# A change to a kernel

A Trainium2 kernel in raw Bass. Each change is traced through the code before it is run; then its result is given, and at the end why.

## The inputs

From the reference program:

~~~python
D_MODEL = 1024
BATCH = 1
SEQ = 512
DEPTH = 2
CHUNK = 64
N_META = 16
N_MIXERS = 2
D_FF = 4 * D_MODEL
EPS = 1e-6
M_HEADS = 8
M_DQK = D_MODEL // (2 * M_HEADS)
M_DV = D_MODEL // M_HEADS
M_QK = M_HEADS * M_DQK
M_V = M_HEADS * M_DV
M_IN = 2 * M_QK + 2 * M_V + 2 * M_HEADS
M_CHUNK = 64
A_HEADS = 8
A_DH = D_MODEL // (2 * A_HEADS)
A_DV = 2 * A_DH
Q_BLOCK = 128
SUBLN_EPS = 1e-5
N_MLSTM = (DEPTH + 1) // 2
N_DIFF = DEPTH // 2
kernel_name = "hybrid_mlstm_diffattn_stream_encoder"
_drawn_inputs = setup_inputs
def setup_inputs(seed: int = 0) -> dict:
    key = jax.random.key(seed)
    ks = jax.random.split(key, 16)
    nrm = jax.random.normal
    f32 = jnp.float32
    x = nrm(ks[0], (BATCH, SEQ, D_MODEL), f32)
    meta_tokens = nrm(ks[1], (N_META, D_MODEL), f32)
    norm_gains = 1.0 + 0.02 * nrm(ks[2], (DEPTH, 2, D_MODEL), f32)
    mlstm_w_in = nrm(ks[3], (N_MLSTM, D_MODEL, M_IN), f32) * D_MODEL ** -0.5
    ig_bias = 0.1 * nrm(ks[4], (N_MLSTM, M_HEADS), f32)
    fg_bias = jnp.linspace(3.0, 6.0, M_HEADS, dtype=f32)[None, :] + 0.1 * nrm(ks[5], (N_MLSTM, M_HEADS), f32)
    mlstm_b_gate = jnp.concatenate([ig_bias, fg_bias], axis=-1)
    mlstm_head_gain = 1.0 + 0.02 * nrm(ks[6], (N_MLSTM, M_V), f32)
    mlstm_w_out = nrm(ks[7], (N_MLSTM, M_V, D_MODEL), f32) * M_V ** -0.5
    diff_w_in = nrm(ks[8], (N_DIFF, D_MODEL, 3 * D_MODEL), f32) * D_MODEL ** -0.5
    diff_lambda = 0.1 * nrm(ks[9], (N_DIFF, 4, A_DH), f32)
    diff_head_gain = 1.0 + 0.02 * nrm(ks[10], (N_DIFF, A_HEADS * A_DV), f32)
    diff_w_out = nrm(ks[11], (N_DIFF, A_HEADS * A_DV, D_MODEL), f32) * (A_HEADS * A_DV) ** -0.5
    mlp_w_up = nrm(ks[12], (DEPTH, D_MODEL, D_FF), f32) * D_MODEL ** -0.5
    mlp_w_down = nrm(ks[13], (DEPTH, D_FF, D_MODEL), f32) * D_FF ** -0.5
    final_gain = 1.0 + 0.02 * nrm(ks[14], (D_MODEL,), f32)
    return {"x": x, "meta_tokens": meta_tokens, "norm_gains": norm_gains,
            "mlstm_w_in": mlstm_w_in, "mlstm_b_gate": mlstm_b_gate,
            "mlstm_head_gain": mlstm_head_gain, "mlstm_w_out": mlstm_w_out,
            "diff_w_in": diff_w_in, "diff_lambda": diff_lambda,
            "diff_head_gain": diff_head_gain, "diff_w_out": diff_w_out,
            "mlp_w_up": mlp_w_up, "mlp_w_down": mlp_w_down, "final_gain": final_gain}
def setup_inputs(seed=0):
    import zlib
    import numpy as np
    out = dict(_drawn_inputs(seed))
    spreads = {}
    factors = {'mlstm_head_gain': 5.08, 'diff_lambda': 8.0, 'diff_head_gain': 7.245, 'final_gain': 2.853}
    for name, (base, spread) in spreads.items():
        noise = np.random.default_rng([zlib.crc32(name.encode()), seed]).standard_normal(out[name].shape)
        drawn = base * np.exp(spread * noise) if base else spread * noise
        out[name] = __import__('jax').numpy.asarray(drawn.astype(out[name].dtype))
    for name, factor in factors.items():
        out[name] = (out[name] * factor).astype(out[name].dtype)
    return out
~~~

## The kernel

This version passes the check below. Parts that the changes do not touch are left out, as marked.

~~~python
from contextlib import ExitStack
import math
import concourse.bass as bass
from concourse import mybir
ALU = mybir.AluOpType
ACT = mybir.ActivationFunctionType
AX = mybir.AxisListType
F32 = mybir.dt.float32
F32R = mybir.dt.float32r
BF16 = mybir.dt.bfloat16
ds = bass.ds
P = 128
D = 1024
NMETA = 16
X = 512
T = NMETA + X
HALF = T // 2
CB = D // P
FF = 4096
GROUPS = FF // D
HEADS = 8
DQK = 64
GATE_COL = 3072
FG_ROW = 32
EPS = 1e-6
SUBLN_EPS = 1e-5
LAMBDA_INIT = 0.8 - 0.6 * math.exp(-0.3)
NEG = -1e30
SCORE_SCALE = DQK ** -0.5
NM_MAX = 28.0
RING = 4
RAW = 2
AHEAD = 2
MISSED = [(7, 6), (14, 12)]
CAME = [(0, 0, 0), (9, 9, 8)]
U_IN0, U_OUT0, U_MLP0 = 0, 24, 32
U_IN1, U_OUT1, U_MLP1 = 96, 120, 128
U_END = 192
ALL = [(0, HALF), (HALF, HALF)]
SEQ = [(NMETA, X)]
B_SUM = 6
B_S0, B_ND = 2, 6
QSPLIT = 256
PIECES = [(0, 0, 256, B_S0, 0), (1, 128, 256, B_S0, 256),
# ... lines 45 to 47 left out
DCOL = [sum(q[2] - q[1] for q in PIECES[:n]) for n in range(len(PIECES) + 1)]
DW = DCOL[-1]
D_FULL = DCOL[-2]
P_BANKS = [(B_S0, 384, 0), (B_S0 + 1, 416, 384), (B_S0 + 2, 272, 800), (B_S0 + 3, 272, 1072)]
P_CUTS = [(0, 800), (800, D_FULL), (D_FULL, DW)]
DIAG = [(DCOL[0], 128), (DCOL[1], 128), (DCOL[5], 128), (DCOL[3], 128), (DCOL[6], 16)]
B_SC, B_TR1, B_PV1 = (2, 4), 6, 7
LAST_BANKS = [0, 1, 2, 3, 0, 1, 0, 1]
OUT_BANKS = [(4, 5), (6, 7), (2, 3), (1, 0)]
# ... lines 57 to 59 left out
def wait(eng, sem, value):
    if not isinstance(value, int) or value > 0:
        eng.wait_ge(sem, value)
def heads_loop(eng, lead, step, tail=1):
    pairs = (HEADS - 1 - lead) // 2
    for h in range(-lead, 1):
        step(h, h % 2, h // 2)
    with eng.Fori(0, pairs) as i:
        step(i * 2 + 1, 1, i)
        step(i * 2 + 2, 0, i + 1)
    for h in range(2 * pairs + 1, HEADS + tail):
        step(h, h % 2, h // 2)
def exists(h):
    return not isinstance(h, int) or 0 <= h < HEADS
def program(nc, a, out):
    with ExitStack() as ctx:
        cursor = [(nc.sbuf_base + 63) // 64 * 64]
        limit = nc.sbuf_usable_end
        def place(name, shape, dt, where, end):
            size = 2 if dt == BF16 else 4
            for n in shape[1:]:
                size *= n
            size = (size + 31) // 32 * 32
            assert where[0] + size <= end, (name, where[0] + size - end)
            t = nc.alloc_sbuf_tensor_at(name, shape, dt, offset=where[0])
            where[0] += size
            return t
        def new(name, shape, dt=F32):
            return place(name, shape, dt, cursor, limit)
# ... lines 89 to 156 left out
        vth1 = [place(f"vth1{par}", [P, 4, P], F32R, w0, limit) for par in range(2)]
        vtl1 = [place(f"vtl1{par}", [P, 4, P], F32R, w0, limit) for par in range(2)]
        vmeta = [place(f"vmeta{par}", [96, P], F32R, w0, limit) for par in range(2)]
# ... lines 160 to 162 left out
        att_meta = place("att_meta", [96, X], F32R, w0, limit)
# ... lines 164 to 174 left out
        ps = ctx.enter_context(nc.psum_tensor("ps", [P, 8, 512], F32))
        gate_rows = nc.dram_tensor("gate_rows", [2 * HEADS, T], F32).ap()
        def sem(name):
            return ctx.enter_context(nc.semaphore(name))
        def sems(names):
            return [sem(n) for n in names.split()]
        raw_in = [sem(f"raw_in{i}") for i in range(RAW)]
        mrow_in = [sem(f"mrow_in{i}") for i in range(2)]
        nrow_in = [sem(f"nrow_in{i}") for i in range(2)]
        small_in, gains_in, more_in, meta_come, lamv_in, m_sent, nm_sent, out_sent = sems("small_in gains_in more_in meta_come lamv_in m_sent nm_sent out_sent")
        ones_made, consts, ident_made, gain_t, gain_rd, gw_zero, gwh_done, gw_ready = sems(
            "ones_made consts ident_made gain_t gain_rd gw_zero gwh_done gw_ready")
        x_t, hx_rd, meta_t0, hm_rd = sems("x_t hx_rd meta_t0 hm_rd")
        split_hi, split_lo, unit_done, evac = sems("split_hi split_lo unit_done evac")
        h_ready, yh_done, y_ready, sq_done, acc_done, sum_done, ln_done, rb_ready = sems(
            "h_ready yh_done y_ready sq_done acc_done sum_done ln_done rb_ready")
        relu_done, sqa_done, ah_done, a_ready = sems("relu_done sqa_done ah_done a_ready")
        gate_mm, gate_dve, gate_act, u_t, ucol_rd = sems("gate_mm gate_dve gate_act u_t ucol_rd")
        sq_hi, sq_lo, sq_hi1, sq_lo1 = sems("sq_hi sq_lo sq_hi1 sq_lo1")
        p_done, ph_done, vh_done, vl_done = sems("p_done ph_done vh_done vl_done")
        stack_hi, stack_lo, v_t, dpre, dexp, dready, emn_done = sems(
            "stack_hi stack_lo v_t dpre dexp dready emn_done")
        s_done, p_ready, pv_done, den_done, num_rd, den_sq, x_rd, ssq_done, t_rd = sems(
            "s_done p_ready pv_done den_done num_rd den_sq x_rd ssq_done t_rd")
        lsig, w_done, hln_done, e_done, rs_rd, z_mul, zh_rd, z_ready = sems(
            "lsig w_done hln_done e_done rs_rd z_mul zh_rd z_ready")
        x_in = [sem(f"x_in{i}") for i in range(4)]
        unit_in = [sem(f"unit_in{i}") for i in range(3)]
        half_in = sem("half_in")
        qhi_done, qlo_done, khi_done, klo_done, v_t1, vt_rd1, meta_t, meta_rd = sems(
            "qhi_done qlo_done khi_done klo_done v_t1 vt_rd1 meta_t meta_rd")
        pv_done1, pv_rd1, ssq_done1, hln_done1, rs_rd1, z_mul1, zh_rd1 = sems(
            "pv_done1 pv_rd1 ssq_done1 hln_done1 rs_rd1 z_mul1 zh_rd1")
        sc_done = [sem(f"sc_done{c}") for c in range(2)]
        max_done = [sem(f"max_done{c}") for c in range(2)]
        exp_done = [sem(f"exp_done{c}") for c in range(2)]
        rden_rd, e1_rd, attn_rd, at_t, at_rd, atl_rd = sems("rden_rd e1_rd attn_rd at_t at_rd atl_rd")
        mask_base, mask_half, mask_made, qm_done, vtl_rd1, metal_rd = sems(
            "mask_base mask_half mask_made qm_done vtl_rd1 metal_rd")
        lam_dve, lam_act = sems("lam_dve lam_act")
        hg_done, fsum, fln, frs, fmul_act, fmul_dve = sems("hg_done fsum fln frs fmul_act fmul_dve")
        out_t = [sem(f"out_t{i}") for i in range(2)]
        w_in0, w_in1 = a["mlstm_w_in"][0], a["diff_w_in"][0]
        w_out0, w_out1 = a["mlstm_w_out"][0], a["diff_w_out"][0]
        def columns(w, c0, n):
            return w.rearrange("(k p) m -> p k m", p=P)[:, :, ds(c0, n)]
        def halves(t):
            return t.rearrange("p (s n) -> p s n", s=2)
        def banks(u, spans):
            b = 2 * (u % 2)
            return ps[:, b:b + 2, 0:HALF] if len(spans) == 2 else ps[:, u % 4, 0:X]
        def tokens(t, spans):
            return halves(t) if len(spans) == 2 else t[:, NMETA:T]
# ... lines 228 to 230 left out
            def load_x(j):
                sp.dma_start(xin[:, :, 256 * j:256 * j + 256],
                             a["x"][0].rearrange("(i p) d -> p i d", p=P)[:, :, 256 * j:256 * j + 256]).then_inc(x_in[j], 16)
# ... lines 234 to 239 left out
            def load(slot, src, split=None):
                if split is not None:
                    sp.wait_ge(split_lo, split)
                sp.dma_start(raw[:, slot, :, :], src).then_inc(raw_in[slot], 16)
            def load_unit(slot, src, split):
                sp.wait_ge(split_lo, split)
                sp.dma_start(raw[:, slot // 2, :, P * (slot % 2):P * (slot % 2) + P], src).then_inc(unit_in[slot], 16)
            def load_halves(w, c0, c1):
                sp.dma_start(raw[:, 0, :, 0:DQK], columns(w, c0, DQK)).then_inc(unit_in[0], 16)
                sp.dma_start(raw[:, 0, :, DQK:P], columns(w, c1, DQK)).then_inc(half_in, 16)
            def head0(h, split):
                for j in range(3):
                    if split is not None:
                        sp.wait_ge(split_lo, split + j)
                    elif j > 0:
                        load_x(j + 1)
                    if j == 0:
                        load_halves(w_in0, h * DQK, h * DQK + D // 2)
                    else:
                        sp.dma_start(raw[:, j // 2, :, P * (j % 2):P * (j % 2) + P],
                                     columns(w_in0, h * P + D * j, P)).then_inc(unit_in[j], 16)
            def out_weights(w, base):
                if base == U_OUT0:
                    sp.wait_ge(split_lo, base - 2)
                    load_halves(w, 0, DQK)
                else:
                    load_unit(0, columns(w, 0, P), base - 2)
                load_unit(1, columns(w, P, P), base - 1)
                load(1, columns(w, 256, 256), base)
                for j in range(2):
                    load(j, columns(w, 512 + 256 * j, 256), base + 4 + 2 * j - 2)
            def mlp(layer, base):
                up = a["mlp_w_up"][layer]
                down = a["mlp_w_down"][layer].rearrange("(g k p) m -> g p k m", k=CB, p=P)
                with sp.Fori(0, GROUPS) as g:
                    for j in range(4):
                        load(j % 2, columns(up, g * D + 256 * j, 256), g * 16 + (base + 2 * j - 2))
                    for j in range(4):
                        src = down[ds(g, 1), :, :, 256 * j:256 * j + 256].rearrange("g p k m -> p (g k) m")
                        load(j % 2, src, g * 16 + (base + 8 + 2 * j - 2))
# ... lines 280 to 295 left out
        def _(pool):
# ... lines 297 to 319 left out
            def m_row(n, p):
                pool.dma_start(mbc[p][:, :], gate_rows[ds(n, 1), :].broadcast_to([P, T])).then_inc(mrow_in[p], 16)
            def nm_row(n, p):
                pool.dma_start(nmbc[p][:, :], gate_rows[ds(n + HEADS, 1), :].broadcast_to([P, T])).then_inc(nrow_in[p], 16)
# ... lines 324 to 342 left out
            nc.gpsimd.memset(qmask[0:64, :], NEG)
            nc.gpsimd.memset(kmask[0:64, :], 1.0).then_inc(mask_base, 1)
            for par in range(2):
                nc.gpsimd.memset(vmeta[par][:, :].bitcast(F32), 0.0).then_inc(mask_made, 1)
            pool.wait_ge(mask_base, 1)
            nc.gpsimd.affine_select(out=qmask[0:64, :], in_=qmask[0:64, :], compare_op=ALU.is_ge, fill=0.0, base=0,
                                    pattern=[[1, X]], channel_multiplier=-P)
            nc.gpsimd.affine_select(out=kmask[0:64, :], in_=kmask[0:64, :], compare_op=ALU.is_ge, fill=0.0,
                                    base=-NMETA - 64, pattern=[[1, T]], channel_multiplier=-P).then_inc(mask_base, 1)
            pool.wait_ge(mask_base, 2)
            nc.gpsimd.affine_select(out=qmask[0:64, :], in_=qmask[0:64, :], compare_op=ALU.is_ge, fill=0.0, base=63,
                                    pattern=[[-1, X]], channel_multiplier=P)
            nc.gpsimd.affine_select(out=kmask[0:64, :], in_=kmask[0:64, :], compare_op=ALU.is_ge, fill=0.0,
                                    base=NMETA + P - 1, pattern=[[-1, T]], channel_multiplier=P).then_inc(mask_base, 1)
            pool.wait_ge(mask_half, 1)
            for par in (1, 0):
                if par == 0:
                    pool.wait_ge(unit_done, U_IN1)
                for c in range(2):
                    b1 = 64 - 64 * c
                    nc.gpsimd.tensor_copy(qm[par][c][b1:b1 + 64, :], qmask[b1:b1 + 64, :]).then_inc(mask_made, 1)
                    nc.gpsimd.tensor_copy(khm[par][c][b1:b1 + 64, :], kmask[b1:b1 + 64, :]).then_inc(mask_made, 1)
            pool.wait_ge(mask_made, 10)
            nc.gpsimd.memset(att_meta[:, :].bitcast(F32), 0.0).then_inc(mask_made, 1)
            with pool.Fori(0, HEADS) as i:
                pool.wait_ge(sq_hi1, i + 1)
# ... lines 369 to 371 left out
        def _(act):
            def copy(o, i, scale=1.0):
                return nc.scalar.activation(o, i, ACT.Copy, scale=scale)
            def split(u, k, layer):
                if isinstance(u, int) and u >= U_END:
                    return
                if k % 2 == 0:
                    missed = 16 * MISSED[layer][k // 2]
                    act.wait_ge(raw_in[k // 2], (u - k) * 4 + (16 - missed))
                wait(act, unit_done, u - RING + 1)
                copy(wh[:, k, :, :], raw[:, k // 2, :, P * (k % 2):P * (k % 2) + P]).then_inc(split_hi, 1)
            def split_unit(u, j, layer, head):
                act.wait_ge(unit_in[j], head * 16 + (CAME[layer][j] + 1) * 16)
                if layer == 0 and j == 0:
                    act.wait_ge(half_in, head * 16 + 16)
                wait(act, unit_done, u - 2)
                copy(wh[:, j, :, :], raw[:, j // 2, :, P * (j % 2):P * (j % 2) + P]).then_inc(split_hi, 1)
            def norm_prep(n, b, spans):
                t0 = spans[0][0]
                copy(yh[:, b, t0:T], h[:, b, t0:T], gains[:, 8 * n + b:8 * n + b + 1]).then_inc(yh_done, 1)
                wait(act, acc_done, 8 * n + b if n > 0 else b - 1)
                sq = tbuf if n == 0 and b % 2 else abuf
                nc.scalar.activation(sq[:, t0:T], h[:, b, t0:T], ACT.Square).then_inc(sq_done, 1)
            def norm_factor(n, spans, bank=B_SUM):
                act.wait_ge(sum_done, n + 1)
                src = ps[:, bank:bank + 2, 0:HALF] if len(spans) == 2 else ps[:, bank, 0:X]
                nc.scalar.activation(tokens(rb[:, :], spans), src, ACT.Ln, bias=eps_d[:, 0:1], scale=1.0 / D).then_inc(ln_done, 1)
                act.wait_ge(ln_done, n + 1)
                nc.scalar.activation(tokens(rb[:, :], spans), tokens(rb[:, :], spans), ACT.Exp, scale=-0.5).then_inc(rb_ready, 1)
# ... lines 401 to 424 left out
            def decays(n1, par):
                act.wait_ge(dpre, n1 + 1)
                d = dmat
                nc.scalar.activation(d[:, 0:D_FULL], d[:, 0:D_FULL], ACT.Exp, scale=-1.0)
                nc.scalar.activation(d[0:16, D_FULL:DW], d[0:16, D_FULL:DW], ACT.Exp, scale=-1.0).then_inc(dexp, 1)
            def row(par, pair):
                act.wait_ge(nrow_in[1 - par], pair * 16 + 16 * (par + 1))
                nc.scalar.activation(nmbc[1 - par][:, :], nmbc[1 - par][:, :], ACT.Exp, scale=2.0).then_inc(emn_done, 1)
# ... lines 433 to 503 left out
            def out_product(layer, base, n, spans):
                for k in range(8):
                    if k < 6:
                        split(base + k + 4, k % 4, layer)
                    act.wait_ge(h_ready, base_h(n) + k + 1)
                    norm_prep(n, k, spans)
            def base_h(n):
                return 8 * (n - 1)
            def up_units(layer, base, g_all, spans, factor=None):
                t0 = spans[0][0]
                for k in range(8):
                    split(base + (k + AHEAD), (k + AHEAD) % 4, layer)
                    if factor is not None and k == 0:
                        norm_factor(factor, spans)
                    act.wait_ge(relu_done, g_all * 8 + (k + 1))
                    nc.scalar.activation(abuf[:, t0:T], tbuf[:, t0:T], ACT.Square).then_inc(sqa_done, 1)
                    nc.scalar.activation(ah[:, k, t0:T], tbuf[:, t0:T], ACT.Square).then_inc(ah_done, 1)
# ... lines 521 to 547 left out
            mlp(0, U_MLP0, ALL)
            split_unit(U_IN1 + 2, 2, 1, 0)
            norm_factor(2, ALL)
            def scores(n, i, c):
                act.wait_ge(max_done[c], n + 1)
                if c == 0:
                    wait(act, attn_rd, n - 1)
                w = NMETA + P * (i + 1)
                b = B_SC[c]
                src = ps[:, b, 0:w] if i < 3 else ps[:, b:b + 2, 0:HALF]
                e = es[c][i % 2]
                dst = e[:, 0:w] if i < 3 else halves(e[:, :])
                nc.scalar.activation(dst, src, ACT.Exp, bias=stat[:, i % 2, c:c + 1],
                                     accum_out=stat[:, i % 2, 2 + c:3 + c]).then_inc(exp_done[c], 1)
            def turned(hd, n, i):
                act.wait_ge(at_t, n + 1)
                if i == 0:
                    wait(act, pv_done1, hd)
                copy(ath[:, 0:i + 1, P * i:P * (i + 1)],
                     ps[:, B_TR1, 0:P * (i + 1)].rearrange("p (s t) -> p s t", t=P)).then_inc(at_rd, 1)
            def keys_hi(par, c):
                b0, b1 = 64 * c, 64 - 64 * c
                k = kf1[b0:b0 + 64, :]
                copy(khm[1 - par][c][b0:b0 + 64, :], k)
                copy(klh[1 - par][c][b1:b1 + 64, :], k).then_inc(khi_done, 1)
            def step1(hd, par, pair):
                n1 = hd + 1
                if exists(hd - 1):
                    turned(hd - 1, hd * 4 - 1, 3)
                if exists(hd):
                    scores(hd * 4, 0, 0)
                    scores(hd * 4, 0, 1)
                if exists(hd):
                    act.wait_ge(v_t1, hd + 1)
                    copy(vth1[par][:, :, :], ps[:, B_TR1, :].rearrange("p (s e) -> p s e", e=P))
                    copy(vmeta[par][0:16, :], ps[0:16, B_TR1 + 1, 0:P])
                    copy(vmeta[par][32:48, :], ps[0:16, B_TR1 + 1, 0:P]).then_inc(vt_rd1, 1)
                    if exists(n1):
                        split_unit(n1 * 3 + (U_IN1 + 2), 2, 1, n1)
                    else:
                        act.wait_ge(unit_done, U_OUT1)
                        split(U_OUT1 + 2, 2, 1)
                if exists(hd - 1):
                    act.wait_ge(meta_t, hd)
                    copy(att_meta[0:16, :], ps[0:NMETA, B_TR1, :])
                    copy(att_meta[64:80, :], ps[0:NMETA, B_TR1, :]).then_inc(meta_rd, 1)
                if exists(hd):
                    for c in range(2):
                        scores(hd * 4 + 1, 1, c)
                if exists(hd - 1):
                    act.wait_ge(pv_done1, hd)
                    wait(act, z_ready, hd + (HEADS - 1))
                    copy(zf[:, :], ps[:, B_PV1, :], gains[:, ds(hd + 39, 1)])
                    nc.scalar.activation(abuf[:, NMETA:T], ps[:, B_PV1, :], ACT.Square).then_inc(pv_rd1, 1)
                    act.wait_ge(pv_rd1, hd)
                    copy(sqh1[:, :], abuf[:, NMETA:T]).then_inc(sq_hi1, 1)
                if exists(hd):
                    turned(hd, hd * 4, 0)
                if exists(n1):
                    act.wait_ge(evac, n1 * 3 + (U_IN1 + 1))
                    wait(act, sc_done[1], hd * 4)
                    for c in range(2):
                        b0 = 64 * c
                        last = copy(qst[1 - par][c][b0:b0 + 64, :], qf1[b0:b0 + 64, NMETA:T], SCORE_SCALE)
                    last.then_inc(qhi_done, 1)
                    for c in range(2):
                        b0 = 64 * c
                        last = copy(qm[1 - par][c][b0:b0 + 64, :], qf1[b0:b0 + 64, NMETA:T], SCORE_SCALE)
                    last.then_inc(qm_done, 1)
                    split_unit(n1 * 3 + (U_IN1 + 3), 0, 1, n1 + 1)
                elif exists(hd):
                    split(U_OUT1 + 3, 3, 1)
                if exists(hd):
                    for c in range(2):
                        scores(hd * 4 + 2, 2, c)
                    turned(hd, hd * 4 + 1, 1)
                if exists(n1):
                    act.wait_ge(evac, n1 * 3 + (U_IN1 + 2))
                    keys_hi(par, 0)
                if exists(hd):
                    for c in range(2):
                        scores(hd * 4 + 3, 3, c)
                if exists(n1):
                    keys_hi(par, 1)
                if exists(hd):
                    turned(hd, hd * 4 + 2, 2)
                if exists(hd - 1):
                    act.wait_ge(ssq_done1, hd)
                    nc.scalar.activation(acc[:, NMETA:T], ps[:, B_PV1, :], ACT.Ln, bias=eps_s[:, 0:1]).then_inc(hln_done1, 1)
                    act.wait_ge(hln_done1, hd)
                    nc.scalar.activation(acc[:, NMETA:T], acc[:, NMETA:T], ACT.Exp, scale=-0.5).then_inc(rs_rd1, 1)
                if exists(n1):
                    split_unit(n1 * 3 + (U_IN1 + 4), 1, 1, n1 + 1)
                if exists(hd - 1):
                    act.wait_ge(z_mul1, hd)
                    copy(ah[:, ds(hd - 1, 1), NMETA:T].rearrange("p o t -> p (o t)"), zf[:, :]).then_inc(zh_rd1, 1)
            heads_loop(act, 1, step1)
            out_product(1, U_OUT1, 3, SEQ)
            mlp(1, U_MLP1, SEQ)
            act.wait_ge(fsum, 1)
# ... lines 648 to 655 left out
        def _(dve):
            V = nc.vector
            def split(u, k):
                if isinstance(u, int) and u >= U_END:
                    return
                dve.wait_ge(split_hi, u + 1)
                V.tensor_tensor(wl[:, k, :, :], raw[:, k // 2, :, P * (k % 2):P * (k % 2) + P],
                                wh[:, k, :, :].bitcast(F32), ALU.subtract).then_inc(split_lo, 1)
            def norm_prep(n, b, spans):
                t0 = spans[0][0]
                dve.wait_ge(yh_done, 8 * n + b + 1)
                V.scalar_tensor_tensor(yl[:, b, t0:T], h[:, b, t0:T], gains[:, 8 * n + b:8 * n + b + 1],
                                       yh[:, b, t0:T].bitcast(F32), ALU.mult, ALU.subtract).then_inc(y_ready, 1)
                dve.wait_ge(sq_done, 8 * n + b + 1)
                if b == 0:
                    V.tensor_copy(acc[:, t0:T], abuf[:, t0:T]).then_inc(acc_done, 1)
                else:
                    dve.wait_ge(acc_done, 8 * n + b)
                    V.tensor_tensor(acc[:, t0:T], acc[:, t0:T], abuf[:, t0:T], ALU.add).then_inc(acc_done, 1)
            def scaled(u, k, spans, dest, src=None):
                dve.wait_ge(unit_done, u + 1)
                V.tensor_tensor(tokens(dest, spans), src or banks(k, spans), tokens(rb[:, :], spans), ALU.mult).then_inc(evac, 1)
            dve.wait_ge(gain_t, 1)
            V.tensor_copy(gains[:, 0:32], ps[:, 6, 0:32]).then_inc(gain_rd, 1)
            def x_out(c):
                dve.wait_ge(x_t, c + 1)
                V.tensor_copy(h[:, c, NMETA:T], ps[:, 4 + c % 2, :]).then_inc(hx_rd, 1)
# ... lines 683 to 723 left out
            def blk(t, j):
                return t[:, ds(j, 1), :].rearrange("p o t -> p (o t)")
            def exponents(n1, par, pair):
                wait(dve, p_ready, n1)
                dve.wait_ge(mrow_in[1 - par], pair * 16 + 16 * (par + 1))
                for n, (j, t0, t1, _, _) in enumerate(PIECES):
                    rows = TILES0[j][1]
                    last = V.tensor_scalar(dmat[0:rows, DCOL[n]:DCOL[n + 1]], mbc[1 - par][0:rows, t0:t1],
                                           ucol[0:rows, j, ds(n1, 1)], 0.0, ALU.subtract, ALU.max)
                last.then_inc(dpre, 1)
# ... lines 734 to 815 left out
            def residual(u, k, b, spans, ready=None, src=None):
                dve.wait_ge(unit_done, u + 1)
                ins = V.tensor_tensor(tokens(h[:, b, :], spans), src or banks(k, spans), tokens(h[:, b, :], spans), ALU.add)
                ins.then_inc(evac, 1)
                if ready is not None:
                    dve.wait_ge(evac, u + 1)
                    V.nop().then_inc(h_ready, 1)
            def out_product(base, n, spans):
                for k in range(8):
                    residual(base + k, k, k, spans, ready=n, src=ps[:, 2 * (k % 4):2 * (k % 4) + 2, 0:HALF] if n == 1 else None)
                    if k < 6:
                        split(base + k + 4, k % 4)
                    norm_prep(n, k, spans)
# ... lines 829 to 841 left out
            def down_units(base, spans):
                for k in range(8):
                    split(base + (k + AHEAD), (k + AHEAD) % 4)
                    residual(base + k, k, k, spans)
# ... lines 846 to 876 left out
            dve.wait_ge(lam_dve, 4)
            dve.wait_ge(mask_base, 3)
            V.tensor_copy(qmask[64:128, :], qmask[0:64, :])
            V.tensor_copy(kmask[64:128, :], kmask[0:64, :]).then_inc(mask_half, 1)
            mlp(0, U_MLP0, ALL)
            split(U_IN1 + 2, 2)
            dve.wait_ge(rb_ready, 3)
            def maxima(n, i):
                for c in range(2):
                    dve.wait_ge(sc_done[c], n + 1)
                    w = NMETA + P * (i + 1)
                    if i < 3:
                        V.tensor_reduce(stat[:, i % 2, c:c + 1], ps[:, B_SC[c], 0:w], AX.X, ALU.max,
                                        negate=True).then_inc(max_done[c], 1)
                    else:
                        V.tensor_reduce(stat[:, i % 2, c:c + 1], ps[:, B_SC[c]:B_SC[c] + 2, 0:HALF], AX.XY, ALU.max,
                                        negate=True).then_inc(max_done[c], 1)
            def weights(hd, n, i):
                w = NMETA + P * (i + 1)
                dve.wait_ge(exp_done[0], n + 1)
                dve.wait_ge(exp_done[1], n + 1)
                V.reciprocal(stat[:, i % 2, 4:6], stat[:, i % 2, 2:4]).then_inc(rden_rd, 1)
                dve.wait_ge(rden_rd, n + 1)
                e = es[0][i % 2], es[1][i % 2]
                V.tensor_scalar(e[1][:, 0:w], e[1][:, 0:w], stat[:, i % 2, 5:6], lam[:, 4:5], ALU.mult, ALU.mult).then_inc(e1_rd, 1)
                dve.wait_ge(e1_rd, n + 1)
                wait(dve, at_t, n - 3)
                if i == 0:
                    wait(dve, meta_t, hd)
                V.scalar_tensor_tensor(attn[:, i, 0:w], e[0][:, 0:w], stat[:, i % 2, 4:5], e[1][:, 0:w],
                                       ALU.mult, ALU.add).then_inc(attn_rd, 1)
            def keys_lo(n1, par, c):
                dve.wait_ge(khi_done, n1 * 2 + (c + 1))
                b0 = 64 * c
                V.tensor_tensor(klh[1 - par][c][b0:b0 + 64, :], kf1[b0:b0 + 64, :],
                                khm[1 - par][c][b0:b0 + 64, :].bitcast(F32), ALU.subtract).then_inc(klo_done, 1)
            def turned_lo(n, i):
                dve.wait_ge(at_rd, n + 1)
                V.tensor_tensor(atl[:, 0:i + 1, P * i:P * (i + 1)],
                                ps[:, B_TR1, 0:P * (i + 1)].rearrange("p (s t) -> p s t", t=P),
                                ath[:, 0:i + 1, P * i:P * (i + 1)].bitcast(F32), ALU.subtract).then_inc(atl_rd, 1)
            def values_lo(hd, par):
                dve.wait_ge(vt_rd1, hd + 1)
                V.tensor_tensor(vtl1[par][:, :, :], ps[:, B_TR1, :].rearrange("p (s e) -> p s e", e=P),
                                vth1[par][:, :, :].bitcast(F32), ALU.subtract)
                V.tensor_tensor(vmeta[par][64:80, :], ps[0:16, B_TR1 + 1, 0:P],
                                vmeta[par][0:16, :].bitcast(F32), ALU.subtract).then_inc(vtl_rd1, 1)
            def meta_lo(hd):
                dve.wait_ge(meta_rd, hd + 1)
                V.tensor_tensor(att_meta[32:48, :], ps[0:NMETA, B_TR1, :],
                                att_meta[0:16, :].bitcast(F32), ALU.subtract).then_inc(metal_rd, 1)
            def step1(hd, par, pair):
                n1 = hd + 1
                if exists(hd):
                    maxima(hd * 4, 0)
                if exists(hd - 1):
                    turned_lo(hd * 4 - 1, 3)
                if exists(hd):
                    values_lo(hd, par)
                    weights(hd, hd * 4, 0)
                if exists(n1) and exists(hd):
                    split(n1 * 3 + (U_IN1 + 2), 2)
                elif exists(hd):
                    split(U_OUT1 + 2, 2)
                if exists(hd - 1):
                    meta_lo(hd - 1)
                if exists(hd):
                    maxima(hd * 4 + 1, 1)
                    weights(hd, hd * 4 + 1, 1)
                if exists(n1):
                    scaled(n1 * 3 + U_IN1, 0, SEQ, qf1[:, :],
                           ps[:, 4 if isinstance(hd, int) and hd < 0 else B_Q1, :])
                if exists(hd):
                    turned_lo(hd * 4, 0)
                if exists(n1):
                    split(n1 * 3 + (U_IN1 + 3), 0)
                    dve.wait_ge(qhi_done, n1 + 1)
                    for c in range(2):
                        b0, b1 = 64 * c, 64 - 64 * c
                        last = V.scalar_tensor_tensor(qst[1 - par][c][b1:b1 + 64, :], qf1[b0:b0 + 64, NMETA:T], SCORE_SCALE,
                                                      qst[1 - par][c][b0:b0 + 64, :].bitcast(F32), ALU.mult, ALU.subtract)
                    last.then_inc(qlo_done, 1)
                elif exists(hd):
                    split(U_OUT1 + 3, 3)
                if exists(hd):
                    maxima(hd * 4 + 2, 2)
                    weights(hd, hd * 4 + 2, 2)
                    turned_lo(hd * 4 + 1, 1)
                if exists(n1):
                    scaled(n1 * 3 + (U_IN1 + 1), 0, ALL, kf1[:, :])
                if exists(hd):
                    maxima(hd * 4 + 3, 3)
                if exists(n1):
                    keys_lo(n1, par, 0)
                if exists(hd):
                    weights(hd, hd * 4 + 3, 3)
                if exists(n1):
                    keys_lo(n1, par, 1)
                if exists(hd):
                    turned_lo(hd * 4 + 2, 2)
                if exists(hd - 1):
                    dve.wait_ge(rs_rd1, hd)
                    V.tensor_tensor(zf[:, :], zf[:, :], acc[:, NMETA:T], ALU.mult).then_inc(z_mul1, 1)
                if exists(n1):
                    wait(dve, v_t1, n1)
                    scaled(n1 * 3 + (U_IN1 + 2), 0, ALL, vf1[:, :],
                           ps[:, 2:4, 0:HALF] if isinstance(hd, int) and hd < 0 else None)
                    split(n1 * 3 + (U_IN1 + 4), 1)
                if exists(hd - 1):
                    dve.wait_ge(zh_rd1, hd)
                    V.tensor_tensor(blk(al, hd - 1)[:, NMETA:T], zf[:, :], blk(ah, hd - 1)[:, NMETA:T].bitcast(F32),
                                    ALU.subtract).then_inc(z_ready, 1)
            heads_loop(dve, 1, step1)
            out_product(U_OUT1, 3, SEQ)
            mlp(1, U_MLP1, SEQ)
            dve.wait_ge(frs, 1)
            for i in range(4):
# ... lines 994 to 996 left out
        def _(pe):
# ... lines 998 to 1011 left out
            def unit(u, k, mh, ml, spans, block_wait=None):
                if len(spans) == 2:
                    blocks(u, k % 4, mh, ml, spans, 2 * (k % 2), u - 1, block_wait=block_wait)
                else:
                    blocks(u, k % 4, mh, ml, spans, k % 4, u - 3, block_wait=block_wait)
            def mean_squares(n, spans, bank=B_SUM):
                pe.wait_ge(acc_done, 8 * n + 8)
                for s, (t0, w) in enumerate(spans):
                    last = mm(ps[:, bank + s, 0:w], ones, acc[:, t0:t0 + w], start=True, stop=True)
                last.then_inc(sum_done, 1)
            def y_block(n):
                return lambda kb: pe.wait_ge(y_ready, 8 * n + kb + 1)
            def z_block(layer):
                return lambda kb: pe.wait_ge(z_ready, HEADS * layer + kb + 1)
            def part0(n1, j, kb0, kb1):
                first = isinstance(n1, int) and n1 == 0
                if first and j == 2:
                    pe.wait_ge(ln_done, 1)
                blocks(n1 * 3 + j, j, yh, yl, ALL, 2 * j if first else 0, 0 if first else n1 * 3 + j, kb0, kb1)
            def out_part0(k, kb0, kb1):
                if kb0 == 0 and k > 0:
                    pe.wait_ge(p_ready, HEADS)
                blocks(U_OUT0 + k, k, ah, al, ALL, 2 * k, U_OUT0, kb0, kb1, z_block(0))
            def weighted(par, passes, done):
                seen = set()
                for n, (j, t0, t1, _, _) in enumerate(PIECES):
                    rows = TILES0[j][1]
                    b, c = (B_ND, t0) if t1 <= QSPLIT else (B_ND + 1, t0 - QSPLIT)
                    for i, (what, lo) in enumerate(passes):
                        p = (plo if lo else phi)[0:rows, DCOL[n]:DCOL[n + 1]]
                        last = mm(ps[:, b, c:c + t1 - t0], what(rows, j), p, start=(b not in seen),
                                  stop=(n in (1, len(PIECES) - 1) and i == len(passes) - 1))
                        seen.add(b)
                last.then_inc(done, 1)
# ... lines 1046 to 1105 left out
            def turn_x(c):
                pe.wait_ge(x_in[c // 2], 16)
                wait(pe, hx_rd, c - 1)
                for i in range(4):
                    last = nc.tensor.transpose(ps[:, 4 + c % 2, P * i:P * (i + 1)], xin[:, i, P * c:P * (c + 1)], ident[:, :])
                last.then_inc(x_t, 1)
# ... lines 1112 to 1151 left out
                def group(u0, g, first=False):
                    for k in range(8):
                        unit(u0 + k, k, yh, yl, spans, y_block(2 * layer + 1) if first and k == 0 else None)
                        if first and k == 0:
                            mean_squares(2 * layer + 1, spans)
                    for k in range(8):
                        unit(u0 + (8 + k), k, ah, al, spans,
                             (lambda kb: pe.wait_ge(a_ready, g * 8 + (kb + 1))) if k == 0 else None)
# ... lines 1160 to 1162 left out
            mlp(0, U_MLP0, ALL)
            def part(n1, j, kb0, kb1, block_wait=None):
                free = n1 * 3 + (U_IN1 + (-2, 0, 2)[j])
                first = isinstance(n1, int) and n1 == 0
                bank = B_Q1 if j == 0 else 0
                if first:
                    free, bank = (U_IN1 - 1, U_IN1 - 1, U_IN1)[j], (4, 0, 2)[j]
                blocks(n1 * 3 + (U_IN1 + j), j, yh, yl, SEQ if j == 0 else ALL, bank, free, kb0, kb1, block_wait)
            def scores(n, i, par):
                w = NMETA + P * (i + 1)
                cuts = [(0, w)] if i < 3 else ALL
                for c in range(2):
                    wait(pe, exp_done[c], n)
                    tile = slice(P * i, P * (i + 1))
                    for s, (t0, w_) in enumerate(cuts):
                        o = ps[:, B_SC[c] + s, 0:w_]
                        mm(o, qm[par][c][:, tile], khm[par][c][:, t0:t0 + w_], start=True, stop=False)
                        last = mm(o, qst[par][c][:, tile], klh[par][c][:, t0:t0 + w_], start=False, stop=True)
                    last.then_inc(sc_done[c], 1)
            def turn(n, i):
                pe.wait_ge(attn_rd, n + 1)
                wait(pe, atl_rd, n)
                for s in range(i + 1):
                    last = nc.tensor.transpose(ps[:, B_TR1, P * s:P * (s + 1)],
                                               attn[:, i, NMETA + P * s:NMETA + P * (s + 1)], ident[:, :])
                last.then_inc(at_t, 1)
            def output(n, par):
                pe.wait_ge(metal_rd, n + 1)
                mm(ps[:, B_PV1, :], vmeta[par][:, :], att_meta[:, :], start=True, stop=False)
                for s in range(4):
                    for m, (v, w) in enumerate(((vth1, ath), (vth1, atl), (vtl1, ath))):
                        last = mm(ps[:, B_PV1, P * s:X], v[par][:, s, :], w[:, s, P * s:X], start=False,
                                  stop=(s == 3 and m == 2))
                last.then_inc(pv_done1, 1)
            def turn_meta(n):
                pe.wait_ge(vtl_rd1, min(n + 2, HEADS) if isinstance(n, int) else n + 2)
                pe.wait_ge(atl_rd, n * 4 + 4)
                for i in range(4):
                    last = nc.tensor.transpose(ps[0:NMETA, B_TR1, P * i:P * (i + 1)], attn[:, i, 0:NMETA], ident[:, :])
                last.then_inc(meta_t, 1)
            def squares(n):
                pe.wait_ge(pv_rd1, n + 1)
                pe.wait_ge(sq_lo1, n + 1)
                for m, sq in enumerate((sqh1, sql1)):
                    last = mm(ps[:, B_PV1, :], head_mean[:, :], sq[:, :], start=(m == 0), stop=(m == 1))
                last.then_inc(ssq_done1, 1)
            def out_part(k, kb0, kb1):
                if kb0 == 0 and k == 2:
                    pe.wait_ge(exp_done[0], 4 * HEADS)
                blocks(U_OUT1 + k, k, ah, al, SEQ, k, U_OUT1, kb0, kb1, z_block(1))
            def step1(hd, par, pair):
                n1, nxt = hd + 1, exists(hd + 1)
                last_head = isinstance(hd, int) and hd == HEADS - 1
                if exists(hd):
                    pe.wait_ge(qlo_done, n1)
                    pe.wait_ge(qm_done, n1)
                    pe.wait_ge(klo_done, n1 * 2)
                    if isinstance(hd, int) and hd == 0:
                        pe.wait_ge(mask_made, 11)
                        pe.wait_ge(evac, U_IN1 + 3)
                    scores(hd * 4, 0, par)
                if not exists(hd) and exists(hd - 1):
                    out_part(2, 0, 6)
                if exists(hd - 1):
                    turn(hd * 4 - 1, 3)
                if nxt:
                    if isinstance(hd, int) and hd < 0:
                        part(n1, 0, 0, CB, y_block(2))
                        mean_squares(2, ALL)
                    else:
                        part(n1, 0, 0, 2)
                elif last_head:
                    out_part(0, 0, 3)
                if exists(hd):
                    pe.wait_ge(evac, hd * 3 + (U_IN1 + 3))
                    wait(pe, atl_rd, hd * 4)
                    wait(pe, hln_done1, hd - 1)
                    for s, (t0, w) in enumerate(TILES1):
                        o = ps[:, B_TR1, P * s:P * (s + 1)] if w == P else ps[0:w, B_PV1, 0:P]
                        last = nc.tensor.transpose(o, vf1[:, t0:t0 + w], ident[:, :])
                    last.then_inc(v_t1, 1)
                    if nxt:
                        part(n1, 0, 2, 5)
                    elif last_head:
                        out_part(0, 3, 5)
                if exists(hd - 1):
                    turn_meta(hd - 1)
                    if not exists(hd):
                        out_part(3, 0, 3)
                if exists(hd):
                    if nxt:
                        part(n1, 0, 5, 6)
                    scores(hd * 4 + 1, 1, par)
                if exists(hd - 1):
                    output(hd - 1, 1 - par)
                if exists(hd):
                    if nxt:
                        part(n1, 0, 6, CB)
                    elif last_head:
                        out_part(0, 5, 6)
                        out_part(1, 0, 1)
                    wait(pe, metal_rd, hd)
                    wait(pe, vtl_rd1, hd + 1)
                    turn(hd * 4, 0)
                if nxt:
                    part(n1, 1, 0, 2)
                elif last_head:
                    out_part(1, 1, 3)
                if exists(hd):
                    scores(hd * 4 + 2, 2, par)
                    turn(hd * 4 + 1, 1)
                if nxt:
                    part(n1, 1, 2, CB)
                elif last_head:
                    out_part(1, 3, 5)
                if exists(hd - 1):
                    if not exists(hd):
                        out_part(3, 3, 6)
                if exists(hd):
                    if nxt:
                        pe.wait_ge(evac, n1 * 3 + (U_IN1 + 1))
                    scores(hd * 4 + 3, 3, par)
                if exists(hd - 1):
                    squares(hd - 1)
                if exists(hd):
                    turn(hd * 4 + 2, 2)
                if nxt:
                    part(n1, 2, 0, CB)
                elif last_head:
                    out_part(1, 5, 6)
            heads_loop(pe, 1, step1)
            for k in range(4):
                out_part(k, 6, 7)
            for k in range(4):
                out_part(k, 7, CB)
            for k in range(4, 8):
                unit(U_OUT1 + k, k, ah, al, SEQ)
            mlp(1, U_MLP1, SEQ)
            def turn_out(c, tiles):
                pe.wait_ge(hg_done, c + 1)
                for i in tiles:
                    last = nc.tensor.transpose(ps[:, OUT_BANKS[i][c // 4], P * (c % 4):P * (c % 4 + 1)],
                                               hg[:, c, P * i:P * (i + 1)], ident[:, :])
                    if c % 4 == 3:
                        last.then_inc(out_t[c // 4], 1)
# ... lines 1308 to 1329 left out
_INS = ["x", "meta_tokens", "norm_gains", "mlstm_w_in", "mlstm_b_gate", "mlstm_head_gain", "mlstm_w_out",
        "diff_w_in", "diff_lambda", "diff_head_gain", "diff_w_out", "mlp_w_up", "mlp_w_down", "final_gain"]
_OUTS = [((1, X, D), "float32")]
def kernel(**inputs):
# ... lines 1334 to 1339 left out
    for name in _INS:
        arr = _np.ascontiguousarray(inputs[name])
        arrays[f"in_{name}_dram"] = arr
        args[name] = nc.dram_tensor(f"in_{name}_dram", arr.shape, _mybir.dt.from_np(arr.dtype), kind="ExternalInput").ap()
    shape, dtype = _OUTS[0]
    out = nc.dram_tensor("out_0_dram", shape, _mybir.dt.from_np(_np.dtype(dtype)), kind="ExternalOutput").ap()
# ... lines 1346 to 1349 left out
~~~

## The check

Each version is built for the chip and then run in the instruction-level simulator with its race detector on. The run must end, and the outputs must be finite and agree with the reference within bounds. A version can fail by a data race, a semaphore race, a deadlock, NaN or inf, wrong values, a read of memory that it has not written, or a refusal by the build. The simulator fills memory that was never written with NaN and refuses most reads of bytes that still belong to an earlier tile.

## Change 1, to the kernel above

~~~diff
--- before.py
+++ after.py
@@ -209,8 +209,8 @@
         max_done = [sem(f"max_done{c}") for c in range(2)]
         exp_done = [sem(f"exp_done{c}") for c in range(2)]
         rden_rd, e1_rd, attn_rd, at_t, at_rd, atl_rd = sems("rden_rd e1_rd attn_rd at_t at_rd atl_rd")
-        mask_base, mask_half, mask_made, qm_done, vtl_rd1, metal_rd = sems(
-            "mask_base mask_half mask_made qm_done vtl_rd1 metal_rd")
+        mask_base, mask_half, mask_made, qm_done, vtl_rd1, metal_rd, vm_rd1, meta_dup = sems(
+            "mask_base mask_half mask_made qm_done vtl_rd1 metal_rd vm_rd1 meta_dup")
         lam_dve, lam_act = sems("lam_dve lam_act")
         hg_done, fsum, fln, frs, fmul_act, fmul_dve = sems("hg_done fsum fln frs fmul_act fmul_dve")
         out_t = [sem(f"out_t{i}") for i in range(2)]
@@ -579,9 +579,9 @@
                     scores(hd * 4, 0, 1)
                 if exists(hd):
                     act.wait_ge(v_t1, hd + 1)
-                    copy(vth1[par][:, :, :], ps[:, B_TR1, :].rearrange("p (s e) -> p s e", e=P))
+                    copy(vth1[par][:, :, :], ps[:, B_TR1, :].rearrange("p (s e) -> p s e", e=P)).then_inc(vt_rd1, 1)
                     copy(vmeta[par][0:16, :], ps[0:16, B_TR1 + 1, 0:P])
-                    copy(vmeta[par][32:48, :], ps[0:16, B_TR1 + 1, 0:P]).then_inc(vt_rd1, 1)
+                    copy(vmeta[par][32:48, :], ps[0:16, B_TR1 + 1, 0:P]).then_inc(vm_rd1, 1)
                     if exists(n1):
                         split_unit(n1 * 3 + (U_IN1 + 2), 2, 1, n1)
                     else:
@@ -589,8 +589,8 @@
                         split(U_OUT1 + 2, 2, 1)
                 if exists(hd - 1):
                     act.wait_ge(meta_t, hd)
-                    copy(att_meta[0:16, :], ps[0:NMETA, B_TR1, :])
-                    copy(att_meta[64:80, :], ps[0:NMETA, B_TR1, :]).then_inc(meta_rd, 1)
+                    copy(att_meta[0:16, :], ps[0:NMETA, B_TR1, :]).then_inc(meta_rd, 1)
+                    copy(att_meta[64:80, :], ps[0:NMETA, B_TR1, :]).then_inc(meta_dup, 1)
                 if exists(hd):
                     for c in range(2):
                         scores(hd * 4 + 1, 1, c)
@@ -610,6 +610,11 @@
                         b0 = 64 * c
                         last = copy(qst[1 - par][c][b0:b0 + 64, :], qf1[b0:b0 + 64, NMETA:T], SCORE_SCALE)
                     last.then_inc(qhi_done, 1)
+                if exists(hd):
+                    for c in range(2):
+                        scores(hd * 4 + 2, 2, c)
+                    turned(hd, hd * 4 + 1, 1)
+                if exists(n1):
                     for c in range(2):
                         b0 = 64 * c
                         last = copy(qm[1 - par][c][b0:b0 + 64, :], qf1[b0:b0 + 64, NMETA:T], SCORE_SCALE)
@@ -617,20 +622,15 @@
                     split_unit(n1 * 3 + (U_IN1 + 3), 0, 1, n1 + 1)
                 elif exists(hd):
                     split(U_OUT1 + 3, 3, 1)
-                if exists(hd):
-                    for c in range(2):
-                        scores(hd * 4 + 2, 2, c)
-                    turned(hd, hd * 4 + 1, 1)
                 if exists(n1):
                     act.wait_ge(evac, n1 * 3 + (U_IN1 + 2))
                     keys_hi(par, 0)
                 if exists(hd):
                     for c in range(2):
                         scores(hd * 4 + 3, 3, c)
+                    turned(hd, hd * 4 + 2, 2)
                 if exists(n1):
                     keys_hi(par, 1)
-                if exists(hd):
-                    turned(hd, hd * 4 + 2, 2)
                 if exists(hd - 1):
                     act.wait_ge(ssq_done1, hd)
                     nc.scalar.activation(acc[:, NMETA:T], ps[:, B_PV1, :], ACT.Ln, bias=eps_s[:, 0:1]).then_inc(hln_done1, 1)
@@ -919,6 +919,7 @@
                 dve.wait_ge(vt_rd1, hd + 1)
                 V.tensor_tensor(vtl1[par][:, :, :], ps[:, B_TR1, :].rearrange("p (s e) -> p s e", e=P),
                                 vth1[par][:, :, :].bitcast(F32), ALU.subtract)
+                dve.wait_ge(vm_rd1, hd + 1)
                 V.tensor_tensor(vmeta[par][64:80, :], ps[0:16, B_TR1 + 1, 0:P],
                                 vmeta[par][0:16, :].bitcast(F32), ALU.subtract).then_inc(vtl_rd1, 1)
             def meta_lo(hd):
@@ -928,38 +929,31 @@
             def step1(hd, par, pair):
                 n1 = hd + 1
                 if exists(hd):
-                    maxima(hd * 4, 0)
-                if exists(hd - 1):
-                    turned_lo(hd * 4 - 1, 3)
-                if exists(hd):
                     values_lo(hd, par)
                     weights(hd, hd * 4, 0)
+                if exists(hd - 1):
+                    meta_lo(hd - 1)
                 if exists(n1) and exists(hd):
                     split(n1 * 3 + (U_IN1 + 2), 2)
                 elif exists(hd):
                     split(U_OUT1 + 2, 2)
-                if exists(hd - 1):
-                    meta_lo(hd - 1)
                 if exists(hd):
                     maxima(hd * 4 + 1, 1)
-                    weights(hd, hd * 4 + 1, 1)
                 if exists(n1):
                     scaled(n1 * 3 + U_IN1, 0, SEQ, qf1[:, :],
                            ps[:, 4 if isinstance(hd, int) and hd < 0 else B_Q1, :])
                 if exists(hd):
+                    weights(hd, hd * 4 + 1, 1)
                     turned_lo(hd * 4, 0)
+                    maxima(hd * 4 + 2, 2)
                 if exists(n1):
-                    split(n1 * 3 + (U_IN1 + 3), 0)
                     dve.wait_ge(qhi_done, n1 + 1)
                     for c in range(2):
                         b0, b1 = 64 * c, 64 - 64 * c
                         last = V.scalar_tensor_tensor(qst[1 - par][c][b1:b1 + 64, :], qf1[b0:b0 + 64, NMETA:T], SCORE_SCALE,
                                                       qst[1 - par][c][b0:b0 + 64, :].bitcast(F32), ALU.mult, ALU.subtract)
                     last.then_inc(qlo_done, 1)
-                elif exists(hd):
-                    split(U_OUT1 + 3, 3)
-                if exists(hd):
-                    maxima(hd * 4 + 2, 2)
+                if exists(hd):
                     weights(hd, hd * 4 + 2, 2)
                     turned_lo(hd * 4 + 1, 1)
                 if exists(n1):
@@ -968,6 +962,9 @@
                     maxima(hd * 4 + 3, 3)
                 if exists(n1):
                     keys_lo(n1, par, 0)
+                    split(n1 * 3 + (U_IN1 + 3), 0)
+                elif exists(hd):
+                    split(U_OUT1 + 3, 3)
                 if exists(hd):
                     weights(hd, hd * 4 + 3, 3)
                 if exists(n1):
@@ -981,6 +978,10 @@
                     wait(dve, v_t1, n1)
                     scaled(n1 * 3 + (U_IN1 + 2), 0, ALL, vf1[:, :],
                            ps[:, 2:4, 0:HALF] if isinstance(hd, int) and hd < 0 else None)
+                    maxima(n1 * 4, 0)
+                if exists(hd):
+                    turned_lo(hd * 4 + 3, 3)
+                if exists(n1):
                     split(n1 * 3 + (U_IN1 + 4), 1)
                 if exists(hd - 1):
                     dve.wait_ge(zh_rd1, hd)
@@ -1188,6 +1189,7 @@
                 last.then_inc(at_t, 1)
             def output(n, par):
                 pe.wait_ge(metal_rd, n + 1)
+                pe.wait_ge(meta_dup, n + 1)
                 mm(ps[:, B_PV1, :], vmeta[par][:, :], att_meta[:, :], start=True, stop=False)
                 for s in range(4):
                     for m, (v, w) in enumerate(((vth1, ath), (vth1, atl), (vtl1, ath))):
@@ -1251,17 +1253,18 @@
                         out_part(3, 0, 3)
                 if exists(hd):
                     if nxt:
-                        part(n1, 0, 5, 6)
+                        part(n1, 0, 5, 7)
                     scores(hd * 4 + 1, 1, par)
-                if exists(hd - 1):
-                    output(hd - 1, 1 - par)
-                if exists(hd):
                     if nxt:
-                        part(n1, 0, 6, CB)
+                        part(n1, 0, 7, CB)
                     elif last_head:
                         out_part(0, 5, 6)
                         out_part(1, 0, 1)
+                if exists(hd - 1):
+                    output(hd - 1, 1 - par)
+                if exists(hd):
                     wait(pe, metal_rd, hd)
+                    wait(pe, meta_dup, hd)
                     wait(pe, vtl_rd1, hd + 1)
                     turn(hd * 4, 0)
                 if nxt:
~~~

### Trace

1. The hunks, in order.
   - Two semaphores are added, `vm_rd1` and `meta_dup`.
   - ACT values: `vt_rd1` moves to the `vth1` copy (bank 6). `vm_rd1` follows both `vmeta` copies (bank 7).
   - ACT meta: `meta_rd` moves to the first `att_meta` copy. `meta_dup` follows the second. Both read bank 6, rows 0:16.
   - ACT: `scores(hd*4+2)` and `turned(...,1)` move ahead of the `qm` copies and `split_unit(+3)`. `turned(...,2)` moves ahead of `keys_hi(par, 1)`.
   - DVE `values_lo` gains a `vm_rd1` wait.
   - DVE `step1`: the first `maxima` and `turned_lo(...,3)` move to the end of the previous step. `meta_lo`, `scaled` q, `maxima` 2 and the `+3` split are reordered.
   - PE: `output` waits `meta_dup`, `part(n1,0,...)` is cut at 7, `output` moves after those blocks, and `turn(hd*4,0)` also waits `meta_dup`.

2. Is the early `maxima(n1*4, 0)` a cycle? At hd=-1 DVE waits `sc_done[c]` >= 1. PE in step 0 needs `qlo_done` 1, `qm_done` 1, `klo_done` 2, `mask_made` 11 and `evac` U_IN1+3. DVE's increments among these all precede `maxima`, and `scaled` v supplies the last evac. Pool needs `mask_half` and `unit_done`, both earlier. For hd=3, n=16: PE waits `exp_done` 16, whose maxima and exp belong to step 3. For hd=7, `exists(n1)` is false, so no 33rd reduction is issued. No cycle here.

3. Does that maximum overwrite a live `stat`? It writes `stat[:,0,0:2]`, last read by the exp of n=hd*4+2. PE's `scores(hd*4+3)` waited `exp_done` = hd*4+3, and the new scores wait one more. The next exp writes `stat[:,0,2:4]` and `es[c][0]`. It sits behind `wait(act, attn_rd, n - 1)`, which for n=16 is 15 and covers `weights(14)`. `maxima` 1 and 2 use the other parity or a finished one. The reads and writes are ordered.

4. Can `turned_lo(hd*4+3,3)` block in step hd? It needs `at_rd` hd*4+4, from ACT's first item in step hd+1. ACT leaves step hd after `z_mul1` >= hd, which DVE has already incremented. PE's turn needs `attn_rd` hd*4+4 and `atl_rd` hd*4+3, both already issued. At hd=7 PE first runs `out_part(2,0,6)`, with `exp_done[0]` 32 and `z_ready` at most 8+6=14. The 14th comes from step 6, so the later 15th is not needed. ACT's `z_ready` hd+7=15 for hd=8 comes after that turn. This proceeds.

5. The `+3` split: in ACT it follows `turned(...,1)`, in DVE it follows `keys_lo(n1,par,0)`. At hd=0, `split_unit(U_IN1+6)` needs `unit_done` >= U_IN1+4, the q unit finished by `part(1,0,7,CB)`. `khi_done` comes after that ACT split, so DVE finds `split_hi` done. PE needs the low half in step 1. Counts stay in order: +2, +3, +4. At hd=7 `split(U_OUT1+3,3)` precedes step 8's `out_part(3)`. This closes.

6. The ACT/DVE/PE chain in a middle step, hd=3: DVE does `scaled` q before `weights(13)`. PE gives `sc_done` 14, then `output(2)`, then `turn(12)`. ACT does exp 13, the PV reads, `turned(12)`, `qhi`, exp 14, `turned(13)`, `qm`. DVE does `turned_lo(12)`, `maxima(14)`, low q, `weights(14)`. ACT's exp 14 needs only `maxima(14)`, and `turned(13)` needs `attn_rd` 14. The later `turned(14)` needs `at_t` 15, reached after `squares(2)` and `weights(14)`. None depends on `keys_hi(par,1)`. This drains.

7. Is `qf1` overwritten while `qm` reads it? `khi_done` is incremented after `qm` on ACT, and DVE waits for it in `keys_lo` before the same step's `scaled` v, which is the next write of those bytes (`qf1` is `vf1`). The Trainium skill's TensorE page calls ACT strict FIFO. The later `khi_done` increment sits behind those copies, so the read is protected.

8. Values path: after `vt_rd1` DVE reads `ps[:, 6]` while ACT reads `ps[0:16, 7, 0:P]`. Those are different banks. DVE touches bank 7 only after `vm_rd1`, which follows both ACT reads. PE's vmeta use is behind `vtl_rd1`. This split is sound.

9. Meta path: ACT now issues
   `copy(att_meta[0:16, :], ps[0:NMETA, B_TR1, :]).then_inc(meta_rd, 1)`
   `copy(att_meta[64:80, :], ps[0:NMETA, B_TR1, :]).then_inc(meta_dup, 1)`.
   DVE does `dve.wait_ge(meta_rd, hd + 1)` and then reads `ps[0:NMETA, B_TR1, :]`. Is DVE ordered with the second ACT read? For hd=0, `meta_rd` reaches 1 when the first copy ends. DVE has no `meta_dup` wait. PE's `meta_dup` wait in `output` comes afterwards and does not separate the two readers. Both read bank 6, quadrant 0, 512 columns.

10. Is read against read harmless? The SBUF outputs are disjoint: rows 32:48 and 64:80. The PSUM page of the Trainium skill says that ScalarE and VectorE reads of one bank and quadrant at once raise a collision and mostly return wrong data. Timing does not separate them: DVE's preceding attn write waits for the same `meta_t` that releases ACT, and it covers 144 columns against ACT's 512 per copy. This happens for all eight heads. Before the change, `meta_rd` came after the second copy and closed the pair.

11. PE overwrites: `turn(hd*4,0)` waits `metal_rd` and `meta_dup`, so bank 6 is not rewritten under either reader. `output` waits both before reading `att_meta`. At hd=8 the same waits stand in `output(7)`. The next ACT write of `att_meta` waits a later `meta_t`, behind the old output in PE order. The moved last-head `out_part(0,5,6)` needs only `z_ready` 14.

12. Weighing: no deadlock or stale value is found. The one uncovered pair is ACT's second meta read against DVE's `meta_lo` on bank 6. It is a PSUM bank conflict by the chip's rule, and the remaining doubt is whether the detector counts two reads. The forecast is a reported bank conflict, with a pass nearly as likely.

Verdict before the run: it fails with a data race (chance of passing: 46 in 100).

### Result

The version failed with a data race.

~~~text
PsumBankConflict: PSUM bank conflict (core 0): DVE READ(ps) and the earlier Activation READ(ps) both use PSUM bank 6, partitions 0-31, and nothing orders them: the earlier instruction is Activation instruction #466 and engine DVE is only synchronized with Activation instructions through #465.
Prior Instruction I-1431 : ACT Activation out=[dt.float32r@att_meta_142_set+32768:[[512, 16], [1, 512]]] in=[dt.float32@ps_set+3072:[[4096, 16], [1, 512]], 0, 1, 0] func=ActivationFunctionType.Copy  update:S[meta_dup]++1
Current Instruction I-3150 : DVE TensorTensor wait:S[meta_rd]>=R[DVE_tmp_3132] out=[dt.float32r@att_meta_142_set+16384:[[512, 16], [1, 512]]] in=[dt.float32@ps_set+3072:[[4096, 16], [1, 512]], dt.float32@att_meta_142_set:[[512, 16], [1, 512]]] op=AluOpType.subtract  update:S[metal_rd]++1
~~~

## Trying a fix

Step 9 found this fault, and step 10 its cost: Activation #466 is the `meta_dup` copy on bank 6, and DVE, waiting only `meta_rd`, is synchronized through #465. `meta_lo` must also wait for `meta_dup`. The values path already has its `vm_rd1` wait, so no second place needs mending.

~~~diff
--- before.py
+++ after.py
@@ -925,4 +925,5 @@
             def meta_lo(hd):
                 dve.wait_ge(meta_rd, hd + 1)
+                dve.wait_ge(meta_dup, hd + 1)
                 V.tensor_tensor(att_meta[32:48, :], ps[0:NMETA, B_TR1, :],
                                 att_meta[0:16, :].bitcast(F32), ALU.subtract).then_inc(metal_rd, 1)
~~~

`meta_dup` is raised by the second ACT copy, so both ACT reads of bank 6 end before DVE reads it, for every head. The counts match: one increment and one target of `hd + 1` per head. That copy waits for nothing beyond the first, so the wait adds no cycle. The reordered steps and the early `maxima` remain untested past the first report; recounting their waits shows no other open pair, so a pass is likely. Chance of passing: 88 in 100.

The patched version passed the check.

The run confirms that the added wait clears the report; the patched version was not run on a chip. It cures the fault: both ACT reads now end before DVE reads the bank. What it gives up is the meta half of the split: `meta_lo` again starts only after the second copy, as before the change. The older `meta_rd` wait and PE's `meta_dup` waits stay, though `metal_rd` now follows `meta_dup`. The values half keeps its early start.

## Why change 1 failed

The deciding rule comes from the message and the Trainium skill's PSUM page: two engines' accesses to one bank and quadrant need an order, reads included. In the passing kernel the single increment of `meta_rd` hung on the second copy, so DVE's one wait covered both ACT reads. On a chip, not run, overlapping reads raise `PSUM_COLLISION` and mostly return wrong data. Overlap is likely, since the same completion releases DVE as ACT goes on to its next copy.

The trace in hindsight. The forecast was right and by the real cause: step 9 found the pair, and step 10 applied the two-reader rule.

Step 10 overreaches in one place: "DVE's preceding attn write waits for the same `meta_t`", followed by "all eight heads". The unordered pair does occur for eight heads, but `weights` runs in `step1` only where `exists(hd)`. That gate therefore precedes `meta_lo` for seven heads, and none stands before it at hd=8. The conflict does not depend on it.

The report settles step 12's doubt whether two reads count. The patched version's pass shows no fault in the retained reordering of steps 2 to 7 under the checker. Step 6 is inexact where it says that ACT's exp 14 needs only `maxima(14)`: for c == 0 `scores` also waits `attn_rd` 13. `weights(12)` gives that count earlier in the DVE order, so the conclusion stands. Steps 4 and 5 lean on the body of `blocks` and on layer 0's `z_ready` increments, which are left out; steps 9 and 10, which found the fault, rest on printed lines.

To carry over. When a semaphore increment moves from the last to an earlier of several accesses that one engine makes to a PSUM bank, check whether the other engine's access that waits on it is still ordered against each of them in that bank and quadrant, by this wait or another, read against read included.
